# A change to a kernel

A Trainium2 kernel in Tile. Each change is traced through the code before it is run; then its result is given, and at the end why.

## The inputs

From the reference program:

~~~python
D_MODEL = 1024
BATCH = 1
SEQ = 256
DEPTH = 1
DEC_BATCH = 1
DEC_SEQ = 2048
PAST_LEN = 512
GRID_W = 64
EXPAND = 2
D_MIX = EXPAND * D_MODEL
D_SSD = D_MIX // 2
D_CONF = D_MIX - D_SSD
SSD_HEAD_DIM = 64
SSD_HEADS = D_SSD // SSD_HEAD_DIM
SSD_GROUPS = 2
HEADS_PER_GROUP = SSD_HEADS // SSD_GROUPS
D_STATE = 128
SSD_CONV_W = 5
SSD_CONV_CH = D_SSD + 2 * SSD_GROUPS * D_STATE
CHUNK = 128
N_DIR = 2
CONF_CONV_W = 31
EPS = 1e-6
I_Z = D_SSD
I_XBC = I_Z + SSD_CONV_CH
I_DT = I_XBC + N_DIR * SSD_HEADS
I_GA = I_DT + D_CONF
I_GB = I_GA + D_CONF
IN_COLS = I_GB + D_CONF
kernel_name = "hybrid_ssd_conformer_diffusion_step"
_drawn_inputs = setup_inputs
def setup_inputs(seed: int = 0) -> dict:
    key = jax.random.key(seed)
    ks = jax.random.split(key, 24)
    f32 = jnp.float32
    nrm = lambda k, shape, s: jax.random.normal(k, shape, f32) * s
    dt0 = jnp.exp(jax.random.uniform(ks[12], (DEPTH, N_DIR, SSD_HEADS), f32,
                                     np.log(1e-3).astype(np.float32), np.log(1e-1).astype(np.float32)))
    return {
        "x_prompt": nrm(ks[0], (BATCH, SEQ, D_MODEL), 1.0),
        "x_sample": nrm(ks[1], (DEC_BATCH, DEC_SEQ, D_MODEL), 1.0),
        "state_ssd": nrm(ks[2], (DEC_BATCH, DEPTH, N_DIR, SSD_HEADS, SSD_HEAD_DIM, D_STATE), 0.1),
        "c": nrm(ks[3], (DEC_BATCH, D_MODEL), 1.0),
        "c_ctx": nrm(ks[4], (D_MODEL,), 1.0),
        "w_mod": nrm(ks[5], (DEPTH, D_MODEL, 3 * D_MODEL), 0.2 * D_MODEL ** -0.5),
        "b_mod": nrm(ks[6], (DEPTH, 3 * D_MODEL), 0.02),
        "g_pre": 1.0 + nrm(ks[7], (DEPTH, D_MODEL), 0.1),
        "g_post": 1.0 + nrm(ks[8], (DEPTH, D_MODEL), 0.1),
        "w_in": nrm(ks[9], (DEPTH, D_MODEL, IN_COLS), D_MODEL ** -0.5),
        "ssd_conv_w": nrm(ks[10], (DEPTH, SSD_CONV_W, SSD_CONV_CH), SSD_CONV_W ** -0.5),
        "ssd_conv_b": nrm(ks[11], (DEPTH, SSD_CONV_CH), 0.01),
        "ssd_a_log": jnp.log(jax.random.uniform(ks[13], (DEPTH, N_DIR, SSD_HEADS), f32, 1.0, 16.0)),
        "ssd_dt_bias": dt0 + jnp.log(-jnp.expm1(-dt0)),
        "ssd_d": 1.0 + nrm(ks[14], (DEPTH, SSD_HEADS), 0.1),
        "ssd_norm_g": 1.0 + nrm(ks[15], (DEPTH, D_SSD), 0.1),
        "conf_conv_w": nrm(ks[16], (DEPTH, CONF_CONV_W, D_CONF), CONF_CONV_W ** -0.5),
        "conf_conv_b": nrm(ks[17], (DEPTH, D_CONF), 0.01),
        "conf_ln_g": 1.0 + nrm(ks[18], (DEPTH, D_CONF), 0.1),
        "conf_ln_b": nrm(ks[19], (DEPTH, D_CONF), 0.01),
        "w_out": nrm(ks[20], (DEPTH, D_MIX, D_MODEL), D_MIX ** -0.5),
    }
def setup_inputs(seed=0):
    import zlib
    import numpy as np
    out = dict(_drawn_inputs(seed))
    spreads = {}
    factors = {'state_ssd': 8.0,
     'g_post': 5.111,
     'ssd_conv_b': 3.146,
     'ssd_d': 7.882,
     'ssd_norm_g': 5.106,
     'conf_conv_b': 8.0,
     'conf_ln_g': 8.0,
     'conf_ln_b': 64.0}
    for name, (base, spread) in spreads.items():
        noise = np.random.default_rng([zlib.crc32(name.encode()), seed]).standard_normal(out[name].shape)
        drawn = base * np.exp(spread * noise) if base else spread * noise
        out[name] = __import__('jax').numpy.asarray(drawn.astype(out[name].dtype))
    for name, factor in factors.items():
        out[name] = (out[name] * factor).astype(out[name].dtype)
    return out
~~~

## The kernel

This version passes the check below.

~~~python
from contextlib import ExitStack
import concourse.bass as bass
import concourse.tile as tile
from concourse import mybir
from concourse.masks import make_identity
from concourse._compat import with_exitstack
F32 = mybir.dt.float32
F32R = mybir.dt.float32r
BF16 = mybir.dt.bfloat16
AF = mybir.ActivationFunctionType
ALU = mybir.AluOpType
MUL, ADD, SUB, MAX, MIN = ALU.mult, ALU.add, ALU.subtract, ALU.max, ALU.min
PSUM = bass.MemoryType.PSUM
DRAM = bass.MemoryType.DRAM
P = 128
D = 1024
KT = D // P
NH = 16
HD = 64
NT = 18
NCTX = 2
LAT = 2048
EPS = 1e-6
HTILES = 9
BLK = 3
BN = BLK * P
NK1 = 6
NK2 = 9
Z0, XBC0, DT0, GA0, GB0, GS0 = 0, 1024, 2560, 2592, 3616, 4640
NCT = 12
N1 = 1026
N2 = 1280
CW = 31
C_CONVW, C_CONVB, C_GPRE, C_NORMG, C_LNG, C_LNB = 0, 60, 72, 80, 88, 96
C_CONFW, C_CONFB, C_C, C_BSH, C_BSC = 104, 352, 360, 376, 384
NCOL = 392
NEG = -1.0e30
LN_FLOOR = 2.0611536181902037e-09
def merge(a, na, b, nb):
    steps, x, y = [], 0, 0
    for _ in range(na + nb):
        if y * na >= x * nb and x < na or y >= nb:
            steps.append(a)
            x += 1
        else:
            steps.append(b)
            y += 1
    return steps
def take(gen, n):
    for _ in range(n):
        yield next(gen, None)
@with_exitstack
def backbone_kernel(ctx, tc, xa, xt_in, cols, rows, wconv, conf_b, gp_row, bg_row, state0, w_mod, w_in, w_out,
                    y_ctx, y_lat, new_state):
    nc = tc.nc
    V, S, G, T, DMA = nc.vector, nc.scalar, nc.gpsimd, nc.tensor, nc.sync
    const = ctx.enter_context(tc.tile_pool(name="const", bufs=1))
    psp = ctx.enter_context(tc.tile_pool(name="psum", bufs=1, space=PSUM))
    drp = ctx.enter_context(tc.tile_pool(name="dram", bufs=1, space=DRAM))
    def bank(tag, name):
        return psp.tile([P, 512], F32, tag=tag, name=name, bufs=4)
    def dram(name, shape):
        return drp.tile(shape, F32, tag=name, name=name)
    XB = [dram(f"xb{h}", [NCT * P, n]) for h, n in ((0, N1), (1, N2))]
    HALO = dram("halo", [NCT, P, 130])
    ZS = [dram(f"zs{h}", [D, HTILES * P]) for h in range(2)]
    GL = [dram(f"gl{j}", [P, NT * P]) for j in range(KT)]
    GS = [dram(f"gs{h}", [D, HTILES * P]) for h in range(2)]
    CVC = dram("cvc", [NCTX * P, D])
    CVL = dram("cvl", [LAT, D])
    YP = [dram(f"yp{i}", [P, D]) for i in range(NT)]
    ST = [dram(f"st{i}", [P, D]) for i in range(NT)]
    LT = [dram(f"lt{h}", [HTILES * 32, P]) for h in range(2)]
    EL = [dram(f"el{h}", [HTILES * 32, P]) for h in range(2)]
    GGD = dram("ggd", [2, D])
    def xb_slice(i, c0, n):
        h = 0 if i < 8 else 1
        off = i * P if i < 2 else (258 + (i - 2) * P if i < 8 else (i - 8) * P)
        return XB[h][c0 * P:(c0 + n) * P, off:off + P].rearrange("(c p) t -> p c t", p=P)
    def chan_slice(buf, i):
        h, il = i // HTILES, i % HTILES
        return buf[h][:, il * P:(il + 1) * P].rearrange("(c p) t -> p c t", p=P)
    ident = const.tile([P, P], F32, name="ident")
    make_identity(nc, ident)
    cv = const.tile([P, NCOL], F32, name="cv")
    DMA.dma_start(cv, cols)
    nhalf = const.tile([P, 1], F32, name="nhalf")
    G.memset(nhalf, -0.5)
    ones = const.tile([P, P], F32, name="ones")
    G.memset(ones, 1.0)
    eTb = const.tile([P, NT, NH], F32, name="eTb")
    S1 = const.tile([P, 2, KT], F32, name="S1")
    SH = const.tile([P, 2, KT], F32, name="SH")
    lnq = const.tile([P, 4, KT], F32, name="lnq")
    V.tensor_scalar(lnq[:, 0, :], cv[:, C_LNG:C_LNG + 8], 0.5, None, MUL)
    V.tensor_scalar(lnq[:, 1, :], cv[:, C_LNB:C_LNB + 8], 0.5, None, MUL)
    V.tensor_scalar(lnq[:, 2, :], cv[:, C_LNG:C_LNG + 8], 0.25, None, MUL)
    V.tensor_scalar(lnq[:, 3, :], cv[:, C_LNB:C_LNB + 8], 0.25, None, MUL)
    b3 = lambda t: t.rearrange("p (h c) -> p h c", c=HD)
    bh = lambda t: t.unsqueeze(2).to_broadcast([P, 8, HD])
    def rstd_of(pool, ms, name):
        r = pool.tile([P, 1], F32, tag="rstd", name=name, bufs=4)
        G.tensor_tensor(r, ms, nhalf, ALU.pow)
        return r
    def decay_rows(dst, i, d):
        h, il = i // HTILES, i % HTILES
        r0 = il * 32 + d * NH
        for j in range(2):
            src = EL[h][r0:r0 + NH, :].rearrange("(q j) l -> j q l", j=2)[j]
            DMA.dma_start(dst[j * HD:(j + 1) * HD], src.partition_broadcast(HD))
    def state_out(d, Ssrc, pool, tag, bufs):
        for g in range(2):
            ps = bank("ss", f"so{d}{g}")
            for c in range(4):
                T.transpose(ps[:, c * P:(c + 1) * P], Ssrc[g][:, c * P:(c + 1) * P], ident)
            so = pool.tile([P, 512], F32, tag=tag, name=f"son{d}{g}", bufs=bufs)
            S.copy(so, ps)
            DMA.dma_start(new_state[d, g * 8:(g + 1) * 8].rearrange("(c h) p n -> (h p) c n", h=2),
                          so.rearrange("p (c n) -> p c n", n=P))
    def state_in(d, Sdst, st):
        DMA.dma_start(st, state0[d].rearrange("(c h) p n -> (h p) c n", h=2))
        for g in range(2):
            ps = bank("ss", f"si{d}{g}")
            for c in range(4):
                T.transpose(ps[:, c * P:(c + 1) * P], st[:, 4 * g + c, :], ident)
            S.copy(Sdst[g], ps)
    ph_h = ExitStack()
    wp = ph_h.enter_context(tc.tile_pool(name="wp", bufs=1, side="right"))
    evp = ph_h.enter_context(tc.tile_pool(name="evp", bufs=1, side="right"))
    ph_b = [ExitStack() for _ in range(BLK)]
    hps = [None] * BLK
    for b in (2, 1, 0):
        hps[b] = ph_b[b].enter_context(tc.tile_pool(name=f"hp{b}", bufs=1, side="right"))
    ph_a = ExitStack()
    pa = ph_a.enter_context(tc.tile_pool(name="pa", bufs=1))
    ph_c = ExitStack()
    cp = ph_c.enter_context(tc.tile_pool(name="cp", bufs=1, side="right"))
    def ev(name):
        return evp.tile([P, BN], F32, tag="ev", name=name, bufs=4)
    def big(name):
        return cp.tile([P, D], F32, tag="x4", name=name, bufs=3)
    def slab(name):
        return cp.tile([P, 1284], F32, tag="c5", name=name, bufs=4)
    rw = pa.tile([P, 64], F32, name="rw")
    DMA.dma_start(rw, rows[0:64].partition_broadcast(P))
    dcol = pa.tile([P, 8], F32, name="dcol")
    for j in range(2):
        DMA.dma_start(dcol[j * HD:(j + 1) * HD],
                      rows[64:80].rearrange("(q j) -> j q", j=2)[j].partition_broadcast(HD))
    nega = pa.tile([P, 32], F32, name="nega")
    S.activation(nega, rw[:, 32:64], AF.Exp)
    V.tensor_scalar(nega, nega, -1.0, None, MUL)
    triu = pa.tile([P, P], F32, name="triu")
    tril = pa.tile([P, P], F32, name="tril")
    G.affine_select(triu, ones, pattern=[[1, P]], compare_op=ALU.is_ge, fill=0.0, base=0, channel_multiplier=-1)
    G.affine_select(tril, ones, pattern=[[-1, P]], compare_op=ALU.is_ge, fill=0.0, base=0, channel_multiplier=1)
    cwh = pa.tile([P, 72], F32, name="cwh")
    V.tensor_scalar(cwh, cv[:, 0:72], 0.5, None, MUL)
    cfb2 = pa.tile([P, 8], F32, name="cfb2")
    V.tensor_scalar(cfb2, cv[:, C_CONFB:C_CONFB + 8], 2.0, None, MUL)
    wdt = pa.tile([P, KT, 32], F32, name="wdt")
    DMA.dma_start(wdt, w_in[:, DT0:DT0 + 32].rearrange("(k p) n -> p k n", p=P))
    DT = pa.tile([P, HTILES, 32], F32, name="DT")
    WB = pa.tile([P, NT, 32], F32, name="WB")
    WS = pa.tile([P, NT, 32], F32, name="WS")
    eTf = pa.tile([P, NT, NH], F32, name="eTf")
    Sf = [pa.tile([P, 512], F32, name=f"Sf{g}") for g in range(2)]
    sc = pa.tile([P, 2, 8], F32, name="sc")
    csl = cv[:, C_C:C_C + 16].rearrange("p (a k) -> p a k", k=8)
    S.activation(sc, csl, AF.Tanh, scale=0.5)
    V.tensor_scalar(sc, sc, 0.5, 0.5, MUL, ADD)
    V.tensor_tensor(sc, sc, csl, MUL)
    mps = bank("mm", "mps")
    xin = {}
    def load_x(b):
        for t in range(BLK):
            i = b * BLK + t
            xin[i] = cp.tile([P, D], F32, tag="x4", name=f"xin{i}", bufs=3)
            DMA.dma_start(xin[i], xa[i * P:(i + 1) * P, :])
    for k in range(KT):
        if k == 5:
            load_x(0)
        wm = [hps[1 + k % 2].tile([P, D], F32, tag="ab"[n], name=f"wm{k}_{n}") for n in range(2)]
        for n in range(2):
            DMA.dma_start(wm[n], w_mod[k * P:(k + 1) * P, n * D:(n + 1) * D])
        for n in range(4):
            T.matmul(mps[32 * n:32 * n + 2, :], sc[:, :, k], wm[n // 2][:, (n % 2) * 512:(n % 2 + 1) * 512],
                     start=(k == 0), stop=(k == KT - 1))
    mcol = bank("ss", "mcol")
    mrow = [slab(f"mrow{a}") for a in range(2)]
    for n in range(4):
        (V.tensor_copy if n % 2 else S.copy)(mrow[n // 2][0:2, (n % 2) * 512:(n % 2 + 1) * 512], mps[32 * n:32 * n + 2, :])
        for q in range(4):
            c = 4 * n + q
            T.transpose(mcol[:, 2 * c:2 * c + 2], mrow[n // 2][0:2, (c % 8) * P:(c % 8 + 1) * P], ident[0:2, 0:2])
    mc = mcol[:, 0:32].rearrange("p (s k a) -> p s a k", s=2, k=8)
    V.tensor_tensor(SH, mc[:, 0], cv[:, C_BSH:C_BSH + 8].unsqueeze(1).to_broadcast([P, 2, 8]), ADD)
    V.tensor_tensor(S1, mc[:, 1], cv[:, C_BSC:C_BSC + 8].unsqueeze(1).to_broadcast([P, 2, 8]), ADD)
    V.tensor_scalar(S1, S1, 1.0, None, ADD)
    V.tensor_tensor(S1, S1, cv[:, C_GPRE:C_GPRE + 8].unsqueeze(1).to_broadcast([P, 2, 8]), MUL)
    def hprep(b, out):
        hh = hps[b % 3].tile([P, KT, BN], F32R, tag="a", name=f"hh{b}")
        hl = hps[b % 3].tile([P, KT, BN], F32R, tag="b", name=f"hl{b}")
        out.append((hh, hl))
        rs = []
        if b * BLK not in xin:
            load_x(b)
        for t in range(BLK):
            i = b * BLK + t
            xt = xin.pop(i)
            junk = cp.tile([P, D], BF16, tag="junk", name=f"xj{i}", bufs=1)
            ms = evp.tile([P, 1], F32, tag="ms", name=f"ms{i}", bufs=3)
            S.activation(junk, xt, AF.Square, accum_out=ms)
            V.tensor_scalar(ms, ms, 1.0 / D, EPS, MUL, ADD)
            rs.append(rstd_of(evp, ms, f"xr{i}"))
        yield
        pr = bank("ss", f"pr{b}")
        for t in range(BLK):
            T.matmul(pr[:, t * P:(t + 1) * P], rs[t].to_broadcast([P, P]), ident, start=True, stop=True)
        pd = bank("ss", f"pd{b}")
        ts = {}
        def split(k):
            t = ts.pop(k)
            q = k % 4
            T.matmul(pd[q * 32:(q + 1) * 32, :BN], wdt[:, k, :], t, start=(k < 4), stop=(k >= 4))
            V.tensor_copy(hh[:, k, :], t)
            (V if k % 4 == 3 else G).tensor_tensor(hl[:, k, :], t, hh[:, k, :].bitcast(F32), SUB)
        for k in range(KT):
            t = ts[k] = ev(f"ht{b}_{k}")
            DMA.dma_start(t, xt_in[k * P:(k + 1) * P, b * BN:(b + 1) * BN])
            V.tensor_tensor(t, t, pr[:, :BN], MUL)
            parts = ((0, 256, 1), (256, BN, 0)) if b == 0 else ((0, BN, 0),)
            for c0, c1, a in parts:
                S.activation(t[:, c0:c1], t[:, c0:c1], AF.Identity, bias=SH[:, a, k:k + 1], scale=S1[:, a, k:k + 1])
            if k > 0:
                split(k - 1)
            yield
        split(KT - 1)
        yield
        d4 = ev(f"d4_{b}")
        S.copy(d4, pd[:, :BN])
        yield
        pt = bank("ss", f"pdt{b}")
        for t in range(BLK):
            T.transpose(pt[:, t * P:(t + 1) * P], d4[:, t * P:(t + 1) * P], ident)
        yield
        t0 = (b % BLK) * BLK
        V.tensor_reduce(DT[:, t0:t0 + BLK, :], pt[:, :BN].rearrange("p (t q h) -> p t h q", t=BLK, q=4),
                        mybir.AxisListType.X, ADD)
        yield
    def load_w(c0):
        wl = wp.tile([P, KT, P], F32R, tag="wl", name=f"wl{c0}_{len(wcols)}", bufs=3)
        wh = wp.tile([P, KT, P], F32R, tag="wh", name=f"wh{c0}_{len(wcols)}", bufs=3)
        for u in range(2):
            ks = slice(4 * u, 4 * u + 4)
            wr = wp.tile([P, 4, P], F32, tag="wr", name=f"wr{c0}_{len(wcols)}{u}", bufs=2)
            DMA.dma_start(wr, w_in[u * 512:(u + 1) * 512, c0:c0 + P].rearrange("(k p) n -> p k n", p=P))
            S.copy(wh[:, ks, :], wr)
            G.tensor_tensor(wl[:, ks, :], wr, wh[:, ks, :].bitcast(F32), SUB)
        return wh, wl
    wcols = []
    for half in range(2):
        wcols += [XBC0 + ct * P for ct in range(NCT)]
        for j in range(8):
            wcols += [GB0 + j * P, GA0 + j * P]
        wcols += [Z0 + j * P for j in range(8)] + [GS0 + j * P for j in range(8)]
    wq = []
    def next_w():
        while len(wq) < 3 and wcols:
            wq.append(load_w(wcols.pop(0)))
        return wq.pop(0)
    def mm_cm(ps, w, h):
        wh, wl = w
        hh, hl = h
        for k in range(KT):
            T.matmul(ps[:, :BN], wh[:, k, :], hh[:, k, :], start=(k == 0), stop=False)
            T.matmul(ps[:, :BN], wh[:, k, :], hl[:, k, :], start=False, stop=False)
            T.matmul(ps[:, :BN], wl[:, k, :], hh[:, k, :], start=False, stop=(k == KT - 1))
            yield
    def dt_post(half):
        n = HTILES
        sl = slice(half * n, half * n + n)
        tb = pa.tile([P, D], F32, tag="el", name=f"dtb{half}", bufs=1)
        dt = pa.tile([P, 512], F32, tag="yo", name=f"dtv{half}", bufs=1)[:, 0:n * 32].rearrange("p (i h) -> p i h", h=32)
        v = DT
        f3 = lambda t, o: t[:, o:o + n * 32].rearrange("p (i h) -> p i h", h=32)
        e, ld = WS[:, sl, :], WB[:, sl, :]
        s, q, s2 = f3(tb, 0), f3(tb, 288), f3(tb, 576)
        lc, tot, la = s, q, s2
        V.tensor_tensor(v, v, rw[:, 0:32].unsqueeze(1).to_broadcast([P, n, 32]), ADD)
        V.scalar_tensor_tensor(e, v, -1.0, v, MUL, MAX)
        S.activation(e, e, AF.Exp, scale=-1.0)
        yield
        V.tensor_scalar(s, e, 2.0, None, ADD)
        V.reciprocal(s, s)
        V.tensor_tensor(s, s, e, MUL)
        V.tensor_tensor(s2, s, s, MUL)
        V.tensor_scalar(q, s2, 1.0 / 15.0, None, MUL)
        for m in (13, 11, 9, 7, 5, 3):
            V.scalar_tensor_tensor(q, q, 1.0 / m, s2, ADD, MUL)
        V.scalar_tensor_tensor(q, q, 1.0, s, ADD, MUL)
        V.tensor_scalar(dt, v, 0.0, None, MAX)
        V.scalar_tensor_tensor(dt, q, 2.0, dt, MUL, ADD)
        V.tensor_scalar(ld, dt, LN_FLOOR, None, MAX)
        yield
        S.activation(ld, ld, AF.Ln)
        yield
        V.tensor_scalar(e, v, 20.0, 0.0, ADD, MIN)
        V.tensor_tensor(ld, ld, e, ADD)
        V.tensor_tensor(la, dt, nega.unsqueeze(1).to_broadcast([P, n, 32]), MUL)
        yield
        pc = bank("ss", f"pc{half}")
        pt = bank("ss", f"pt{half}")
        for d, mat in ((0, triu), (1, tril)):
            T.matmul(pc[:, d * n * NH:(d + 1) * n * NH], mat, la[:, :, d * NH:(d + 1) * NH], start=True, stop=True)
        T.matmul(pt[:, 0:n * 32], ones, la, start=True, stop=True)
        yield
        for d in range(2):
            V.tensor_copy(lc[:, :, d * NH:(d + 1) * NH],
                          pc[:, d * n * NH:(d + 1) * n * NH].rearrange("p (i h) -> p i h", h=NH))
        V.tensor_copy(tot, pt[:, 0:n * 32].rearrange("p (i h) -> p i h", h=32))
        V.tensor_tensor(ld, ld, lc, SUB)
        V.tensor_tensor(e, ld, tot, ADD)
        S.activation(e, e, AF.Exp)
        S.activation(eTf[:, sl, :], tot[:, :, 0:NH], AF.Exp)
        S.activation(eTb[:, sl, :], tot[:, :, NH:32], AF.Exp)
        yield
        lcf = tb[:, 0:288]
        for a in range(3):
            w = min(4, n - 4 * a) * 32
            pl = bank("ss", f"pl{half}{a}")
            T.transpose(pl[:w, 0:P], lcf[:, a * P:a * P + w], ident)
            lr = ev(f"lr{half}{a}")
            V.tensor_copy(lr[:w, 0:P], pl[:w, 0:P])
            S.activation(lr[:w, P:2 * P], pl[:w, 0:P], AF.Exp)
            DMA.dma_start(LT[half][a * P:a * P + w, :], lr[:w, 0:P])
            DMA.dma_start(EL[half][a * P:a * P + w, :], lr[:w, P:2 * P])
        yield
    def xbc_unit(half, ct, hb, tails):
        w = next_w()
        raw = slab(f"raw{half}_{ct}")
        if half == 0:
            G.memset(raw[:, 0:2], 0.0)
            G.memset(raw[:, 258:260], 0.0)
        else:
            DMA.dma_start(raw[:, 0:130], HALO[ct])
            G.memset(raw[:, 1282:1284], 0.0)
        for b in range(BLK):
            ps = bank("mm", f"xp{half}_{ct}_{b}")
            yield from mm_cm(ps, w, hb[b])
            if half == 0 and b == 0:
                S.copy(raw[:, 2:258], ps[:, 0:256])
                S.copy(raw[:, 260:388], ps[:, 256:384])
            else:
                o = (4 if half == 0 else 130) + b * BN
                S.copy(raw[:, o:o + BN], ps[:, 0:BN])
        tails.append(conv5(half, ct, raw))
    def conv5(half, ct, raw):
        n = N1 if half == 0 else N2
        a = slab(f"cva{half}_{ct}")
        S.activation(a[:, :n], raw[:, 0:n], AF.Identity, bias=cwh[:, C_CONVB + ct:C_CONVB + ct + 1],
                     scale=cwh[:, ct * 5:ct * 5 + 1])
        if half == 0:
            DMA.dma_start(HALO[ct], raw[:, 1026:1156])
        yield
        for t in range(1, 5):
            V.scalar_tensor_tensor(a[:, :n], raw[:, t:t + n], cwh[:, ct * 5 + t:ct * 5 + t + 1], a[:, :n], MUL, ADD)
        yield
        S.activation(raw[:, :n], a[:, :n], AF.Tanh)
        yield
        V.scalar_tensor_tensor(a[:, :n], raw[:, :n], 1.0, a[:, :n], ADD, MUL)
        DMA.dma_start(XB[half][ct * P:(ct + 1) * P, :], a[:, :n])
        yield
    def xbc_phase(half, hb, prep, dtp):
        tails = []
        def tail_step():
            if tails and next(tails[0], 0) == 0:
                tails.pop(0)
                if tails:
                    next(tails[0], 0)
        first = [xbc_unit(half, ct, hb, tails) for ct in range(2)]
        for b in range(BLK):
            for u in first:
                for _ in range(8):
                    next(u)
                    if b < BLK - 1:
                        next(prep, None)
        for u in first:
            next(u, None)
        m = 0
        for _ in chain(xbc_unit(half, ct, hb, tails) for ct in range(2, NCT)):
            m += 1
            if m % 5 == 0:
                tail_step()
            if m % 14 == 7:
                next(dtp, None)
        while tails:
            tail_step()
            next(dtp, None)
        for _ in dtp:
            pass
    def gab_unit(half, j, hb):
        wb = next_w()
        wa = next_w()
        for b in range(BLK):
            pg = bank("mm", f"gb{half}_{j}_{b}")
            yield from mm_cm(pg, wb, hb[b])
            th = ev(f"gth{half}_{j}_{b}")
            S.activation(th, pg[:, :BN], AF.Tanh, scale=0.5)
            pa_ = bank("mm", f"ga{half}_{j}_{b}")
            yield from mm_cm(pa_, wa, hb[b])
            V.scalar_tensor_tensor(th, th, 1.0, pa_[:, :BN], ADD, MUL)
            o = (half * BLK + b) * BN
            DMA.dma_start(GL[j][:, o:o + BN], th)
    def silu_unit(half, c0, dst, j, hb):
        w = next_w()
        for b in range(BLK):
            ps = bank("mm", f"sp{half}_{c0}_{j}_{b}")
            yield from mm_cm(ps, w, hb[b])
            th = ev(f"sth{half}_{c0}_{j}_{b}")
            S.activation(th, ps[:, :BN], AF.Tanh, scale=0.5)
            V.scalar_tensor_tensor(th, th, 1.0, ps[:, :BN], ADD, MUL)
            DMA.dma_start(dst[half][j * P:(j + 1) * P, b * BN:(b + 1) * BN], th)
    def gate_rows():
        acc = [slab(f"gacc{a}") for a in range(2)]
        for k in range(KT):
            wg = big(f"wg{k}")
            DMA.dma_start(wg, w_mod[k * P:(k + 1) * P, 2 * D:3 * D])
            for a in range(2):
                if k == 0:
                    V.tensor_scalar(acc[a][:, :D], wg, sc[:, a, 0:1], None, MUL)
                else:
                    V.scalar_tensor_tensor(acc[a][:, :D], wg, sc[:, a, k:k + 1], acc[a][:, :D], MUL, ADD)
            yield
        br = [slab("bgr0")[0:1, :D], slab("bgr1")[0:1, :D]]
        DMA.dma_start(br[0], bg_row)
        DMA.dma_start(br[1], gp_row)
        for a in range(2):
            for n in range(2):
                ps = bank("ss", f"gp{a}{n}")
                cs = slice(n * 512, (n + 1) * 512)
                T.matmul(ps[0:1, :], ones[:, 0:1], acc[a][:, cs], start=True, stop=True)
                o = big(f"gr{a}{n}")[0:1, :512]
                V.tensor_tensor(o, ps[0:1, :], br[0][:, cs], ADD)
                V.tensor_tensor(o, o, br[1][:, cs], MUL)
                DMA.dma_start(GGD[a:a + 1, cs], o)
        yield
    def ctx_conv(j):
        g = big(f"cg{j}")
        G.memset(g[:, 0:15], 0.0)
        G.memset(g[:, 271:286], 0.0)
        DMA.dma_start(g[:, 15:271], GL[j][:, 0:256])
        yield
        acc = g[:, 512:768]
        w0 = C_CONFW + j * CW
        V.tensor_scalar(acc, g[:, 0:256], cv[:, w0:w0 + 1], cfb2[:, j:j + 1], MUL, ADD)
        for t in range(1, CW):
            V.scalar_tensor_tensor(acc, g[:, t:t + 256], cv[:, w0 + t:w0 + t + 1], acc, MUL, ADD)
            if t % 6 == 0:
                yield
        ps = bank("ss", f"cps{j}")
        for t in range(2):
            T.transpose(ps[:, t * P:(t + 1) * P], acc[:, t * P:(t + 1) * P], ident)
        o = g[:, 768:1024]
        S.mul(o, ps[:, :256], 0.5)
        DMA.dma_start(CVC[:, j * P:(j + 1) * P].rearrange("(t p) c -> p t c", p=P),
                      o.rearrange("p (t c) -> p t c", c=P))
        yield
    def lat_conv(j, lp, kbuf):
        cbb = lp.tile([P, HD], F32, tag="cbb", name=f"cbb{j}", bufs=2)
        for h in range(2):
            c0 = j * P + h * 64
            DMA.dma_start(cbb[h * 64:(h + 1) * 64], conf_b[c0:c0 + 64].partition_broadcast(64))
        kd = lp.tile([P, 32, 32], F32, tag="kd", name=f"kd{j}", bufs=1)
        for c4 in range(4):
            src = bass.AP(tensor=wconv.tensor, offset=(j * 4 + c4) * 64 * 32, ap=[[32, 32], [1, 1024]])
            DMA.dma_start(kd[c4 * 32:(c4 + 1) * 32].rearrange("p r g -> p (r g)"), src)
        x = lp.tile([P, 32, 64], F32, tag="cx", name=f"cx{j}", bufs=1)
        src = GL[j][:, 256:].rearrange("(g c) (r w) -> c r g w", c=4, w=64)
        for c4 in range(4):
            DMA.dma_start(x[c4 * 32:(c4 + 1) * 32], src[c4])
        def expand(u):
            kt = kbuf[u % 2]
            for c4 in range(4):
                rs = slice(c4 * 32, (c4 + 1) * 32)
                src = kd[rs].rearrange("p r (h u q) -> u p h q r", h=2, u=4)[u]
                for h in range(2):
                    eng = S.copy if c4 % 2 else V.tensor_copy
                    eng(kt[rs, h * 4:(h + 1) * 4, rs], src[:, h])
        vt = lp.tile([P, 32, HD], F32, tag="cvv", name=f"cvv{j}", bufs=1)
        yield
        expand(0)
        yield
        for u in range(4):
            kt = kbuf[u % 2]
            ps = bank("ss", f"cp{j}_{u}")
            for q in range(4):
                for h in range(2):
                    T.matmul(ps[h * 64:(h + 1) * 64, q * P:(q + 1) * P], x[:, h * 16 + u * 4 + q, :], kt[:, h * 4 + q, :],
                             start=True, stop=True)
            if u < 3:
                expand(u + 1)
            yield
            V.scalar_tensor_tensor(vt[:, ::-1, u * 16:(u + 1) * 16].rearrange("p r c -> p c r"),
                                   ps.rearrange("p (c r) -> p c r", r=32), 0.5,
                                   cbb[:, u * 16:(u + 1) * 16].unsqueeze(2).to_broadcast([P, 16, 32]), MUL, ADD)
        for h in range(2):
            c0 = j * P + h * 64
            DMA.dma_start(CVL[:, c0:c0 + 64].rearrange("(r w) c -> w r c", w=64), vt[h * 64:(h + 1) * 64])
        yield
    def pass_a(i):
        half, il = i // HTILES, i % HTILES
        xT = pa.tile([P, 8, P], F32, tag="xT", name=f"xT{i}", bufs=1)
        DMA.dma_start(xT, xb_slice(i, 0, 8))
        bc = pa.tile([P, 4, P], F32, tag="bc", name=f"bc{i}", bufs=2)
        DMA.dma_start(bc, xb_slice(i, 8, 4))
        el = None
        if i != 0:
            el = pa.tile([P, 8, P], F32, tag="el", name=f"el{i}", bufs=1)
            decay_rows(el, i, 0)
        E = {}
        def load_lb(g, hq):
            for d in range(2):
                lb = pa.tile([P, 4, P], F32, tag=f"lb{d}", name=f"lb{i}{g}{hq}{d}", bufs=4)
                r0 = il * 32 + d * NH + g * 8 + hq * 4
                DMA.dma_start(lb.rearrange("p h l -> p (h l)"),
                              LT[half][r0:r0 + 4, :].rearrange("h l -> (h l)").partition_broadcast(P))
                E[g, hq, d] = lb
        def mask(g, hq):
            for d in range(2):
                sg = 1 - 2 * d
                G.affine_select(E[g, hq, d], E[g, hq, d], pattern=[[0, 4], [sg, P]], compare_op=ALU.is_ge, fill=NEG,
                                base=0, channel_multiplier=-sg)
        def decay(g, hq):
            for d in range(2):
                lb = E[g, hq, d]
                c = d * NH + g * 8 + hq * 4
                for h in range(4):
                    S.activation(lb[:, h, :], lb[:, h, :], AF.Exp, bias=WB[:, i, c + h:c + h + 1])
        def mix(g, hq):
            a = E[g, hq, 0]
            V.tensor_tensor(a, a, E[g, hq, 1], ADD)
            V.tensor_tensor(a, a, cb[:, g, :].unsqueeze(1).to_broadcast([P, 4, P]), MUL)
        xt, px, py, pst, po = {}, {}, {}, {}, {}
        def x_in(g):
            px[g] = bank("ss", f"px{i}{g}")
            for c in range(4):
                T.transpose(px[g][:, c * P:(c + 1) * P], xT[:, 4 * g + c, :], ident)
        def x_out(g):
            xt[g] = pa.tile([P, 512], F32, tag="xt", name=f"xt{i}{g}", bufs=2)
            S.copy(xt[g], px[g])
        xw = {}
        def weigh(g):
            for d in range(2):
                xw[g, d] = pa.tile([P, 512], F32, tag="xw", name=f"xw{i}{g}{d}", bufs=2)
                c = d * NH + g * 8
                V.tensor_tensor(b3(xw[g, d]), b3(xt[g]), bh(WS[:, i, c:c + 8]), MUL)
        def diag(g, hq):
            if hq == 0:
                py[g] = bank("ss", f"py{i}{g}")
            for t in range(4):
                h = hq * 4 + t
                j, q = h % 2, h // 2
                T.matmul(py[g][j * HD:(j + 1) * HD, q * P:(q + 1) * P], xt[g][:, h * HD:(h + 1) * HD],
                         E[g, hq, 0][:, t, :], start=True, stop=True)
        def off(g):
            if i != 0:
                po[g] = bank("ss", f"po{i}{g}")
                for q in range(4):
                    T.matmul(po[g][:, q * P:(q + 1) * P], Sf[g][:, q * P:(q + 1) * P], bc[:, 2 + g, :],
                             start=True, stop=True)
        def state(g, d):
            pst[g, d] = bank("ss", f"pst{i}{g}{d}")
            T.matmul(pst[g, d], bt[:, g, :], xw[g, d], start=True, stop=True)
        def carry(g):
            if i != 0:
                G.tensor_tensor(b3(Sf[g]), b3(Sf[g]), bh(eTf[:, i, g * 8:(g + 1) * 8]), MUL)
                w = pa.tile([P, 4, P], F32, tag="yo", name=f"yo{i}{g}", bufs=1)
                V.tensor_tensor(w, po[g].rearrange("p (q l) -> p q l", l=P), el[:, 4 * g:4 * g + 4, :], MUL)
                po[g] = w
                V.tensor_tensor(Sf[g], Sf[g], pst[g, 0], ADD)
            else:
                V.tensor_copy(Sf[g], pst[g, 0])
        def keep(g):
            sb = pa.tile([P, 512], F32, tag="sb", name=f"sb{i}{g}", bufs=1)
            S.copy(sb, pst[g, 1])
            DMA.dma_start(ST[i][:, g * 512:(g + 1) * 512], sb)
        yg = {}
        def skip(g):
            yg[g] = pa.tile([P, 4, P], F32, tag="yg", name=f"yg{i}{g}", bufs=2)
            G.tensor_tensor(yg[g], xT[:, 4 * g:4 * g + 4, :],
                            dcol[:, 4 * g:4 * g + 4].unsqueeze(2).to_broadcast([P, 4, P]), MUL)
        def close(g):
            y = yg[g]
            V.tensor_tensor(y, y, py[g].rearrange("p (q l) -> p q l", l=P), ADD)
            if i != 0:
                G.tensor_tensor(y, y, po[g], ADD)
            DMA.dma_start(YP[i][:, g * 512:(g + 1) * 512], y.rearrange("p q l -> p (q l)"))
        load_lb(0, 0)
        yield
        pb = bank("ss", f"pb{i}")
        for g in range(2):
            T.transpose(pb[:, g * P:(g + 1) * P], bc[:, g, :], ident)
        for g in range(2):
            T.matmul(pb[:, (2 + g) * P:(3 + g) * P], bc[:, g, :], bc[:, 2 + g, :], start=True, stop=True)
        x_in(0)
        mask(0, 0)
        load_lb(0, 1)
        yield
        bt = pa.tile([P, 2, P], F32, tag="bt", name=f"bt{i}", bufs=1)
        cb = pa.tile([P, 2, P], F32, tag="cb", name=f"cb{i}", bufs=1)
        S.copy(bt, pb[:, 0:256])
        S.copy(cb, pb[:, 256:512])
        x_out(0)
        decay(0, 0)
        x_in(1)
        mask(0, 1)
        load_lb(1, 0)
        yield
        weigh(0)
        mix(0, 0)
        x_out(1)
        decay(0, 1)
        mask(1, 0)
        skip(0)
        load_lb(1, 1)
        yield
        diag(0, 0)
        off(0)
        state(0, 0)
        mix(0, 1)
        decay(1, 0)
        mask(1, 1)
        skip(1)
        yield
        diag(0, 1)
        state(0, 1)
        carry(0)
        weigh(1)
        mix(1, 0)
        decay(1, 1)
        yield
        diag(1, 0)
        off(1)
        state(1, 0)
        keep(0)
        close(0)
        mix(1, 1)
        yield
        diag(1, 1)
        state(1, 1)
        carry(1)
        yield
        keep(1)
        close(1)
        yield
        if i == NCTX - 1:
            state_out(0, Sf, pa, "yo", 1)
            state_in(0, Sf, big("sti0").rearrange("p (q n) -> p q n", n=P))
            yield
    def scan(tiles):
        gens = [pass_a(i) for i in tiles]
        live, t = [], 0
        while gens or live:
            if gens and t % 6 == 0:
                live.append(gens.pop(0))
            for g in list(live):
                if next(g, 0) == 0:
                    live.remove(g)
            t += 1
            yield
    def interleave(blocks, side, n):
        done = 0
        total = len(side)
        for a, _ in enumerate(blocks):
            want = min(total, -(-total * (a + 1) // n))
            while done < want:
                next(side[done], None)
                done += 1
        while done < total:
            next(side[done], None)
            done += 1
    def chain(gens):
        for g in gens:
            yield from g
    def run(gen):
        for _ in gen:
            pass
    def post(half, nb):
        return chain([gab_unit(half, j, hb) for j in range(8)] + [silu_unit(half, Z0, ZS, j, hb) for j in range(8)]
                     + [silu_unit(half, GS0, GS, j, hb) for j in range(nb)])
    hb = []
    run(hprep(0, hb))
    xbc_phase(0, hb, chain([hprep(1, hb), hprep(2, hb)]), dt_post(0))
    extra = chain([gate_rows()] + [ctx_conv(j) for j in range(8)])
    interleave(post(0, 6), merge(scan(range(8)), 51, extra, 9 + 8 * 7), 90 * 8)
    hb2 = []
    last = [silu_unit(0, GS0, GS, 6, hb), silu_unit(0, GS0, GS, 7, hb)]
    prep = hprep(3, hb2)
    for b in range(BLK):
        for u in last:
            for _ in range(8):
                next(u)
                if b > 0:
                    next(prep, None)
    for u in last:
        run(u)
    run(prep)
    hb = hb2
    xbc_phase(1, hb, chain([hprep(4, hb), hprep(5, hb)]), dt_post(1))
    ph_c.close()
    ph_l = ExitStack()
    lp = ph_l.enter_context(tc.tile_pool(name="lp", bufs=1, side="right"))
    kbuf = [lp.tile([P, 8, P], F32, name=f"kbuf{u}") for u in range(2)]
    for u in range(2):
        G.memset(kbuf[u], 0.0)
    blocks = post(1, 5)
    extra = chain([lat_conv(j, lp, kbuf) for j in range(8)])
    sc_ = scan(range(8, NT))
    run(take(blocks, 32))
    interleave(take(blocks, 32), [sc_] * 4, 32)
    interleave(take(blocks, 70 * 8), merge(sc_, 59, extra, 8 * 6), 70 * 8)
    run(sc_)
    run(extra)
    ph_l.close()
    ph_a.close()
    ph_1 = ExitStack()
    wo1 = ph_1.enter_context(tc.tile_pool(name="wo1", bufs=1))
    p0 = ph_1.enter_context(tc.tile_pool(name="p0", bufs=1))
    WH, WL = {}, {}
    def load_wo(k, pool):
        wl = pool.tile([P, D], F32R, name=f"wol{k}", tag=f"wol{k}")
        wh = pool.tile([P, D], F32R, name=f"woh{k}", tag=f"woh{k}")
        wr = p0.tile([P, D], F32, tag=("yh", "yl")[k % 2], name=f"wst{k}", bufs=2)
        DMA.dma_start(wr, w_out[k * P:(k + 1) * P, :])
        if k < 8:
            g = cv[:, C_NORMG + k:C_NORMG + k + 1]
            S.activation(wh, wr, AF.Copy, scale=g)
            V.scalar_tensor_tensor(wl, wr, g, wh.bitcast(F32), MUL, SUB)
        else:
            S.copy(wh, wr)
            (G if k % 2 else V).tensor_tensor(wl, wr, wh.bitcast(F32), SUB)
        WH[k], WL[k] = wh, wl
    y8 = lambda t: t.rearrange("p (q l) -> p q l", l=P)
    Sb = [p0.tile([P, 512], F32, name=f"Sb{g}") for g in range(2)]
    def ytile(name):
        return p1.tile([P, 8, P], F32, tag="y", name=name, bufs=2)
    def ssd_pre(i, first):
        ct = p0.tile([P, 2, P], F32, tag="ct", name=f"ct{i}", bufs=1)
        DMA.dma_start(ct, xb_slice(i, 10, 2))
        y = ytile(f"y{i}")
        DMA.dma_start(y.rearrange("p q l -> p (q l)"), YP[i])
        z = p1.tile([P, 8, P], F32, tag="z", name=f"z{i}", bufs=1)
        DMA.dma_start(z, chan_slice(ZS, i))
        if not first:
            el = p1.tile([P, 8, P], F32, tag="el", name=f"elb{i}", bufs=1)
            decay_rows(el, i, 1)
        for g in range(2):
            gs = slice(4 * g, 4 * g + 4)
            st = p1.tile([P, 512], F32, tag="st", name=f"stl{i}{g}", bufs=1)
            DMA.dma_start(st, ST[i][:, g * 512:(g + 1) * 512])
            if not first:
                po = bank("ss", f"qo{i}{g}")
                for q in range(4):
                    T.matmul(po[:, q * P:(q + 1) * P], Sb[g][:, q * P:(q + 1) * P], ct[:, g, :], start=True, stop=True)
                V.tensor_tensor(el[:, gs, :], el[:, gs, :], y8(po), MUL)
                V.tensor_tensor(y[:, gs, :], y[:, gs, :], el[:, gs, :], ADD)
                G.tensor_tensor(b3(Sb[g]), b3(Sb[g]), bh(eTb[:, i, g * 8:(g + 1) * 8]), MUL)
                G.tensor_tensor(Sb[g], Sb[g], st, ADD)
            else:
                V.tensor_copy(Sb[g], st)
        V.tensor_tensor(y, y, z, MUL)
        S.activation(z, y, AF.Square)
        G.tensor_tensor(z[:, 0:4, :], z[:, 0:4, :], z[:, 4:8, :], ADD)
        G.tensor_tensor(z[:, 0:2, :], z[:, 0:2, :], z[:, 2:4, :], ADD)
        G.tensor_tensor(z[:, 0, :], z[:, 0, :], z[:, 1, :], ADD)
        return y, z
    def ssd_norm(i, yz):
        y, z = yz
        pm = bank("ss", f"pm{i}")
        T.matmul(pm[:, 0:1], z[:, 0, :], ones[:, 0:1], start=True, stop=True)
        ms = p1.tile([P, 1], F32, tag="ms", name=f"yms{i}", bufs=2)
        V.tensor_scalar(ms, pm[:, 0:1], 1.0 / D, 4.0 * EPS, MUL, ADD)
        r = rstd_of(p1, ms, f"yr{i}")
        return y, r, pm
    def ssd_scale(i, yrp):
        y, r, pm = yrp
        T.matmul(pm[:, P:2 * P], r.to_broadcast([P, P]), ident, start=True, stop=True)
        V.tensor_tensor(y, y, pm[:, P:2 * P].unsqueeze(1).to_broadcast([P, 8, P]), MUL)
        return ssd_hl(i, y)
    def ssd_hl(i, y):
        yh = p0.tile([P, 8, P], F32R, tag="yh", name=f"yh{i}", bufs=2)
        yl = p0.tile([P, 8, P], F32R, tag="yl", name=f"yl{i}", bufs=2)
        S.copy(yh, y)
        V.tensor_tensor(yl, y, yh.bitcast(F32), SUB)
        return yh, yl
    for k in range(6):
        load_wo(k, wo1)
        run(take(blocks, 6))
    state_in(1, Sb, p0.tile([P, 8, P], F32, tag="yl", name="sti1", bufs=2))
    p1 = ph_1.enter_context(tc.tile_pool(name="p1", bufs=1))
    order = list(range(NT - 1, NCTX - 1, -1)) + [1, 0]
    gg = {}
    def load_gg(a):
        t = p3.tile([P, D], F32, tag="gg", name=f"gg{a}", bufs=1)
        DMA.dma_start(t, GGD[a].partition_broadcast(P))
        gg[a] = t
    def conf_pre(i):
        n = p2.tile([P, D], F32, tag="cn", name=f"cn{i}", bufs=1)
        DMA.dma_start(n, CVC[i * P:(i + 1) * P, :] if i < 2 else CVL[(i - 2) * P:(i - 1) * P, :])
        bs = p2.tile([P, 12], F32, tag="bs", name=f"bs{i}", bufs=2)
        for h in range(2):
            V.bn_stats(bs[:, 6 * h:6 * h + 6], n[:, h * 512:(h + 1) * 512])
        mv = p2.tile([P, 2], F32, tag="mv", name=f"mv{i}", bufs=2)
        V.bn_aggr(mv, bs)
        V.tensor_scalar(mv[:, 1:2], mv[:, 1:2], EPS, None, ADD)
        r = rstd_of(p2, mv[:, 1:2], f"cr{i}")
        V.tensor_scalar(n, n, mv[:, 0:1], r, SUB, MUL)
        return n
    def conf_act(i, n):
        gs = p2.tile([P, 8, P], F32, tag="gs", name=f"gsl{i}", bufs=1)
        DMA.dma_start(gs, chan_slice(GS, i))
        v = p2.tile([P, 8, P], F32, tag="v", name=f"v{i}", bufs=1)
        for g in range(2):
            ps = bank("ss", f"ct{i}{g}")
            th = p2.tile([P, 4, P], F32, tag="th", name=f"th{i}{g}", bufs=1)
            for c in range(4):
                k = 4 * g + c
                T.transpose(ps[:, c * P:(c + 1) * P], n[:, k * P:(k + 1) * P], ident)
            for c in range(4):
                k = 4 * g + c
                pc = ps[:, c * P:(c + 1) * P]
                S.activation(th[:, c, :], pc, AF.Tanh, bias=lnq[:, 1, k:k + 1], scale=lnq[:, 0, k:k + 1])
                V.tensor_scalar(v[:, k, :], pc, lnq[:, 2, k:k + 1], lnq[:, 3, k:k + 1], MUL, ADD)
            o = slice(4 * g, 4 * g + 4)
            V.scalar_tensor_tensor(v[:, o, :], th, 1.0, v[:, o, :], ADD, MUL)
            V.tensor_tensor(v[:, o, :], v[:, o, :], gs[:, o, :], MUL)
        return v
    def conf_hl(i, v):
        ph = p2.tile([P, 8, P], F32R, tag="ph", name=f"ph{i}", bufs=1)
        pl = p2.tile([P, 8, P], F32R, tag="pl", name=f"pl{i}", bufs=1)
        S.copy(ph, v)
        V.tensor_tensor(pl, v, ph.bitcast(F32), SUB)
        return ph, pl
    def out_part(pso, hl, k0, k1):
        a, b = hl
        for k in range(k0, k1):
            for m, (lhs, w) in enumerate(((a, WH[k]), (a, WL[k]), (b, WH[k]))):
                for n in range(2):
                    T.matmul(pso[n], lhs[:, k % 8, :], w[:, n * 512:(n + 1) * 512],
                             start=(k == 0 and m == 0), stop=(k == 15 and m == 2))
    def finish(i, pso):
        x = p3.tile([P, D], F32, tag="xr", name=f"xr{i}", bufs=1)
        DMA.dma_start(x, xa[i * P:(i + 1) * P, :])
        o = p3.tile([P, D], F32, tag="o", name=f"o{i}", bufs=1)
        ms = p3.tile([P, 2], F32, tag="ms2", name=f"oms{i}", bufs=2)
        for n in range(2):
            S.activation(o[:, n * 512:(n + 1) * 512], pso[n], AF.Square, accum_out=ms[:, n:n + 1])
        V.tensor_tensor(ms[:, 0:1], ms[:, 0:1], ms[:, 1:2], ADD)
        V.tensor_scalar(ms[:, 0:1], ms[:, 0:1], 1.0 / D, EPS, MUL, ADD)
        r = rstd_of(p3, ms[:, 0:1], f"or{i}")
        g = gg[1 if i < NCTX else 0]
        for n in range(2):
            cs = slice(n * 512, (n + 1) * 512)
            V.scalar_tensor_tensor(o[:, cs], pso[n], r, g[:, cs], MUL, MUL)
        V.tensor_tensor(o, o, x, ADD)
        dst = y_ctx[i * P:(i + 1) * P, :] if i < NCTX else y_lat[(i - NCTX) * P:(i - NCTX + 1) * P, :]
        DMA.dma_start(dst, o)
    pso = {}
    def banks(i):
        pso[i] = [bank("mm", f"op{i}_{q}") for q in range(2)]
    i = order[0]
    wo2 = ph_1.enter_context(tc.tile_pool(name="wo2", bufs=1))
    run(take(blocks, 6))
    yz = ssd_pre(i, False)
    run(take(blocks, 6))
    load_wo(6, wo2)
    run(blocks)
    last = [silu_unit(1, GS0, GS, j, hb) for j in range(5, 8)]
    for b in range(BLK):
        for u in last:
            run(take(u, 8))
        if b == 0:
            yr = ssd_norm(i, yz)
            ph_b[0].close()
            wo3 = ph_1.enter_context(tc.tile_pool(name="wo3", bufs=1))
            for k in range(7, 10):
                load_wo(k, wo3)
        if b == 1:
            yh = ssd_scale(i, yr)
            ph_b[1].close()
            p2 = ph_1.enter_context(tc.tile_pool(name="p2", bufs=1))
            n = conf_pre(i)
    for u in last:
        run(u)
    v = conf_act(i, n)
    ph_b[2].close()
    ph_h.close()
    p3 = ph_1.enter_context(tc.tile_pool(name="p3", bufs=1))
    wo4 = ph_1.enter_context(tc.tile_pool(name="wo4", bufs=1, side="right"))
    for k in range(10, 16):
        load_wo(k, wo4)
    load_gg(0)
    yz = ssd_pre(order[1], False)
    for a, i in enumerate(order):
        nxt = order[a + 1] if a + 1 < NT else None
        pt = conf_hl(i, v)
        banks(i)
        out_part(pso[i], yh, 0, 3)
        if nxt is not None:
            n = conf_pre(nxt)
        out_part(pso[i], yh, 3, 8)
        out_part(pso[i], pt, 8, 10)
        if nxt is not None:
            yr = ssd_norm(nxt, yz)
            v = conf_act(nxt, n)
        out_part(pso[i], pt, 10, 12)
        if nxt is not None:
            yh = ssd_scale(nxt, yr)
        out_part(pso[i], pt, 12, 16)
        if a + 2 < NT:
            yz = ssd_pre(order[a + 2], order[a + 2] == NCTX - 1)
        if i == 1:
            load_gg(1)
        finish(i, pso[i])
    state_out(1, Sb, p1, "st", 1)
    ph_1.close()
_SHAPES = [((NCTX * P, D), "float32"), ((LAT, D), "float32"), ((2, NH, HD, P), "float32")]
def kernel(**inputs):
    import numpy as np
    import concourse.bacc as _bacc
    from concourse.bass_utils import run_bass_kernel_spmd as _run
    a = {k: np.asarray(v) for k, v in inputs.items()}
    chan = lambda v, n: v.reshape(n, P).T
    cols = np.concatenate(
        [
            a["ssd_conv_w"][0].T.reshape(NCT, P, 5).transpose(1, 0, 2).reshape(P, NCT * 5),
            chan(a["ssd_conv_b"][0], NCT),
            chan(a["g_pre"][0], 8),
            chan(a["ssd_norm_g"][0], 8),
            chan(a["conf_ln_g"][0], 8),
            chan(a["conf_ln_b"][0], 8),
            a["conf_conv_w"][0].T.reshape(8, P, CW).transpose(1, 0, 2).reshape(P, 8 * CW),
            chan(a["conf_conv_b"][0], 8),
            chan(a["c"][0], 8),
            chan(a["c_ctx"], 8),
            chan(a["b_mod"][0, :D], 8),
            chan(a["b_mod"][0, D:2 * D], 8),
        ],
        axis=1,
    )
    wpad = np.zeros((D, 64), a["conf_conv_w"].dtype)
    wpad[:, 16:16 + CW] = a["conf_conv_w"][0].T
    wconv = wpad.reshape(8, 32, 4, 64).transpose(0, 2, 3, 1)
    xa = np.concatenate([a["x_prompt"][0], a["x_sample"][0]], axis=0)
    arrays = {
        "xa": xa,
        "xt": xa.T,
        "cols": cols,
        "rows": np.concatenate([a["ssd_dt_bias"][0].reshape(-1), a["ssd_a_log"][0].reshape(-1), a["ssd_d"][0]]),
        "wconv": wconv,
        "conf_b": a["conf_conv_b"][0],
        "gp_row": a["g_post"],
        "bg_row": a["b_mod"][:, 2 * D:],
        "state0": a["state_ssd"][0, 0],
        "w_mod": a["w_mod"][0],
        "w_in": a["w_in"][0],
        "w_out": a["w_out"][0],
    }
    arrays = {f"in_{k}": np.ascontiguousarray(v) for k, v in arrays.items()}
    nc = _bacc.Bacc("TRN2", target_bir_lowering=False, num_devices=1)
    args = [nc.dram_tensor(k, v.shape, mybir.dt.from_np(v.dtype), kind="ExternalInput").ap() for k, v in arrays.items()]
    for i, (shape, dtype) in enumerate(_SHAPES):
        args.append(nc.dram_tensor(f"out_{i}", shape, mybir.dt.from_np(np.dtype(dtype)), kind="ExternalOutput").ap())
    with tile.TileContext(nc) as tc:
        backbone_kernel(tc, *args)
    r = _run(nc, [arrays], core_ids=[0])
    o = [r.results[0][f"out_{i}"] for i in range(3)]
    return o[0].reshape(1, NCTX * P, D), o[1].reshape(1, LAT, D), o[2].reshape(1, 1, 2, NH, HD, P)
~~~

## The check

Each version is built for the chip and then run in the instruction-level simulator with its race detector on. The run must end, and the outputs must be finite and agree with the reference within bounds. A version can fail by a data race, a semaphore race, a deadlock, NaN or inf, wrong values, a read of memory that it has not written, or a refusal by the build. The simulator fills memory that was never written with NaN and refuses most reads of bytes that still belong to an earlier tile. Tile gives a tile its slot at its first write; tiles of one tag take their slots in the order in which the code first writes them, while other ready work may be reordered; a deadlock over slots is found when the kernel is built.

## Change 1, to the kernel above

~~~diff
--- before.py
+++ after.py
@@ -24,8 +24,7 @@
 HTILES = 9
 BLK = 3
 BN = BLK * P
-NK1 = 6
-NK2 = 9
+NF = 3
 Z0, XBC0, DT0, GA0, GB0, GS0 = 0, 1024, 2560, 2592, 3616, 4640
 NCT = 12
 N1 = 1026
@@ -140,7 +139,7 @@
     def big(name):
         return cp.tile([P, D], F32, tag="x4", name=name, bufs=3)
     def slab(name):
-        return cp.tile([P, 1284], F32, tag="c5", name=name, bufs=4)
+        return cp.tile([P, 1284], F32, tag="c5", name=name, bufs=5)
     rw = pa.tile([P, 64], F32, name="rw")
     DMA.dma_start(rw, rows[0:64].partition_broadcast(P))
     dcol = pa.tile([P, 8], F32, name="dcol")
@@ -208,9 +207,8 @@
         for t in range(BLK):
             i = b * BLK + t
             xt = xin.pop(i)
-            junk = cp.tile([P, D], BF16, tag="junk", name=f"xj{i}", bufs=1)
             ms = evp.tile([P, 1], F32, tag="ms", name=f"ms{i}", bufs=3)
-            S.activation(junk, xt, AF.Square, accum_out=ms)
+            S.activation(xt, xt, AF.Square, accum_out=ms)
             V.tensor_scalar(ms, ms, 1.0 / D, EPS, MUL, ADD)
             rs.append(rstd_of(evp, ms, f"xr{i}"))
         yield
@@ -254,7 +252,7 @@
         for u in range(2):
             ks = slice(4 * u, 4 * u + 4)
             wr = wp.tile([P, 4, P], F32, tag="wr", name=f"wr{c0}_{len(wcols)}{u}", bufs=2)
-            DMA.dma_start(wr, w_in[u * 512:(u + 1) * 512, c0:c0 + P].rearrange("(k p) n -> p k n", p=P))
+            (nc.scalar if len(wcols) < 4 else DMA).dma_start(wr, w_in[u * 512:(u + 1) * 512, c0:c0 + P].rearrange("(k p) n -> p k n", p=P))
             S.copy(wh[:, ks, :], wr)
             G.tensor_tensor(wl[:, ks, :], wr, wh[:, ks, :].bitcast(F32), SUB)
         return wh, wl
@@ -378,7 +376,7 @@
                 tails.pop(0)
                 if tails:
                     next(tails[0], 0)
-        first = [xbc_unit(half, ct, hb, tails) for ct in range(2)]
+        first = [xbc_unit(half, ct, hb, tails) for ct in range(NF)]
         for b in range(BLK):
             for u in first:
                 for _ in range(8):
@@ -387,8 +385,9 @@
                         next(prep, None)
         for u in first:
             next(u, None)
+        tail_step()
         m = 0
-        for _ in chain(xbc_unit(half, ct, hb, tails) for ct in range(2, NCT)):
+        for _ in chain(xbc_unit(half, ct, hb, tails) for ct in range(NF, NCT)):
             m += 1
             if m % 5 == 0:
                 tail_step()
~~~

### Trace

1. The diff, hunk by hunk.
 - Constants: `NK1` and `NK2` go, `NF = 3` comes.
 - `slab`: tag `c5` in pool `cp` grows from 4 to 5 buffers of [128, 1284] fp32.
 - `hprep`: the bf16 tile `junk` goes, and the Square writes over `xt` (tag `x4`), still with `accum_out=ms`.
 - `load_w`: the `wr` load is issued from `nc.scalar` when `len(wcols) < 4`.
 - `xbc_phase`: `first` holds 3 units instead of 2.
 - `xbc_phase`: one `tail_step()` is added before the chain, which now starts at `ct = NF`.

2. Names. Does anything still use `NK1` or `NK2`? No printed line outside the constants does. `NF` is not rebound in the kernel. `range(NF)` and `range(NF, NCT)` cover 0..2 and 3..11, so all 12 channel tiles are built once, in order, matching the order of `wcols`.

3. Space, in bytes per partition padded to 32, while `cp` is open.
 - `const`: 512+1568+32+512+1152+64+64+128 = 4032.
 - `pa` singles: 256+32+128+512+512+288+32+1024+1152+2304+2304+1152+4096+64 = 13856.
 - `pa` tags: el 4096, yo 2048, xT 4096, bc 4096, lb0 8192, lb1 8192, xt 4096, xw 4096, sb 2048, yg 4096, bt 1024, cb 1024 = 47104.
 - `wp`: 12288+12288+4096 = 28672. `evp`: 6144+96+128 = 6368. Three `hp` pools: 3 × 24576 = 73728.
 - `cp` now: x4 12288, plus c5 at 5136 padded to 5152, times 5 = 25760, giving 38048.
 - Sum: 4032+60960+28672+6368+73728+38048 = 211808. The Trainium skill's SBUF page gives 224 KiB less 16 KiB of descriptor scratch, about 208 KiB. It fits by about 1,000. With `junk` kept, 2048 more would have overrun, so its removal is needed. The later pools open after `ph_c.close()` and do not change.

4. In-place Square. Does anything read `xt` afterwards? `xt = xin.pop(i)` removes the only handle, and the normalised path reads `xt_in` from DRAM instead. The instruction reads each element before writing that same address, both fp32, so the access pattern has no shifted overlap. `accum_out` sums the fp32 results per the Trainium skill's activation-table page, so the previous bf16 output rounding never entered `ms`. The next `x4` tile takes its slot after this accessor, an edge that the scheduler carries.

5. Unit timing in `first`. Each unit yields 8 times per block, 24 in all. In b = 0 there are 24 calls of `next(u)`, each followed by `next(prep)`. `hprep` yields 1+8+1+1+1+1 = 13 times. Is `hb[1]` complete when b = 1 begins? `hprep(1)` is finished at call 13 of 24. Its successor starts at call 14, appends `hb[2]`, and its last `split` falls at call 23. Thus both are written before b = 1. All 26 calls fall within 48, so `DT` is filled before `dtp` first advances at m = 7. In half 1 the same counts apply to `hprep(4)` and `hprep(5)`, whose `hp1` and `hp2` slots were last read by the old half's units, all traced earlier.

6. Weights with three open units. `wh` and `wl` have 3 buffers. Unit 0 loads w0, w1, w2 and takes w0. Unit 1 requests w3, unit 2 requests w4. Can w3 block what frees w0? w3's `S.copy(wh...)` needs w0 released, which needs unit 0's matmuls of b = 1 and 2. Those need `hb`, an `mm` bank and `raw`, none of which needs w3. Units 0..2 use exactly w0..w2, which hold the three slots; unit 3 is the first reader of w3. `wr` holds w3's two halves meanwhile, and w4's halves queue behind them. No cycle appears.

7. `mm` banks, 4 of them. In b = 0 three are taken. Unit 0's first call of b = 1 emits the copy out of its b = 0 bank and then takes the fourth. Unit 1's next bank can use the one unit 0 copied. Each release depends only on an `S.copy` into an already written `raw`. Each unit takes its own bank for each block, so no accumulation group of these units shares a bank with another.

8. Slabs, 5 slots. After `next(u, None)` for each unit, `tails` is conv0, conv1, conv2. The added `tail_step()` gets `None` from conv0, not 0, having first written cva0. First writes run raw0, raw1, raw2, cva0, raw3 (start of unit 3): five slots. Then at m = 5, 10, 15, 20 conv0 goes on, and at m = 20 it ends and cva1 is written. Are slots available? raw0 and cva0 have all accessors behind them; raw1, raw2, raw3 are held: three of five.
 - m = 25: raw4, with raw2 and raw3 waiting and conv1 able to finish.
 - m = 40: cva2, with raw2, raw3, raw4 waiting.
 - m = 49: raw5. m = 60: cva3. m = 120: cva6, whose raw6 was appended at 97. m = 121: raw8.
 - m = 200: cva10, appended at 193. m = 216: unit 11 ends and the `while tails` loop drains the rest.
 Each convolution costs 20 counts of m against a unit's 24, so the backlog shrinks. The slots come from a free pool, so raw2 outliving cva1 does no harm.

9. Data of the tails. `HALO[ct]` is written from `raw[:, 1026:1156]`; the block copies fill to 4 + 1152 = 1156 and the two memsets fill 0:2 and 258:260. Convolution reads with t = 4 end at 1030 in half 0 and 1284 in half 1, where the memset covers 1282:1284. All `XB` rows that a `scan` reads are written before that `scan` is traced. `dtp` gets 15 calls (m = 7 to 203) and then the closing `for`, enough for its few yields.

10. Scalar-queue load. `wcols.pop(0)` runs before the test, so lengths 3, 2, 1, 0 select the last four weight tiles. A plain fp32 copy is legal from ACT. Could ACT wait on itself? The `wr` slot's earlier readers are an `S.copy` issued before it and a GpSimd subtraction that needs only that earlier copy. The completion wait before the following `S.copy` is generated from the tile's write. DMA completion on another queue does not rely on queue order, which the Trainium skill's DMA page says is absent.

11. Weighing. `gate_rows` needs four slabs of five. No fault was met. The riskiest places are the roughly 1,000 bytes of remaining SBUF and the slab sequence with three raws open; step 3's sum and cva0 being written before raw3 with all of conv0 completable close them. The forecast is a pass, with slight doubt about unseen allocator reserves.

Verdict before the run: it passes the check (chance of passing: 88 in 100).

### Result

The version passed the check.

## Why change 1 passed

A near version deadlocked:

~~~text
DeadlockException: Deadlock detected!
Tile wg3_2091 (needed by I-2092, InstDMACopy from kernel.py::427) is waiting for a slot of tag 'x4' of pool 'cp' (bufs=3); all of that tag's slots are held by wg0_1925, wg1_1950, wg2_2016.
Tile cva0_0_896 (needed by I-897, InstActivation from kernel.py::360) is waiting for a slot of tag 'c5' of pool 'cp' (bufs=4); all of that tag's slots are held by raw0_0_413, raw0_1_528, raw0_2_625, raw0_3_877.
Tile wr2176_780_1343 (needed by I-1344, InstDMACopy from kernel.py::256) is waiting for a slot of tag 'wr' of pool 'wp' (bufs=2); all of that tag's slots are held by wr2048_790_1211, wr2048_791_1215.
[cut]
~~~

From that version to this one:

~~~diff
--- before.py
+++ after.py
@@ -140,5 +140,5 @@
         return cp.tile([P, D], F32, tag="x4", name=name, bufs=3)
     def slab(name):
-        return cp.tile([P, 1284], F32, tag="c5", name=name, bufs=4)
+        return cp.tile([P, 1284], F32, tag="c5", name=name, bufs=5)
     rw = pa.tile([P, 64], F32, name="rw")
     DMA.dma_start(rw, rows[0:64].partition_broadcast(P))
@@ -208,7 +208,6 @@
             i = b * BLK + t
             xt = xin.pop(i)
-            junk = cp.tile([P, D], BF16, tag="junk", name=f"xj{i}", bufs=1)
             ms = evp.tile([P, 1], F32, tag="ms", name=f"ms{i}", bufs=3)
-            S.activation(junk, xt, AF.Square, accum_out=ms)
+            S.activation(xt, xt, AF.Square, accum_out=ms)
             V.tensor_scalar(ms, ms, 1.0 / D, EPS, MUL, ADD)
             rs.append(rstd_of(evp, ms, f"xr{i}"))
@@ -387,4 +386,5 @@
         for u in first:
             next(u, None)
+        tail_step()
         m = 0
         for _ in chain(xbc_unit(half, ct, hb, tails) for ct in range(NF, NCT)):
~~~

The `c5` slabs could break most easily. With `NF = 3`, `raw0_0`, `raw0_1` and `raw0_2` are first written before any convolution.

In the near version, unit 3 also writes `raw0_3` before the first `tail_step()` at m = 5. Four slots are then held by four raws. `raw0_0` is released only after `conv5` has read it, and the `S.activation` that reads it writes `cva0_0`, which needs a fifth slot. The message names that wait. The waits on `wr2176_780` and `wg3` are likely knock-on.

Here `tail_step()` stands before the chain, so the order is raw0, raw1, raw2, cva0, raw3, and `bufs=5` holds all five. All of conv0 can then run, and it is traced complete at m = 15, before cva1 at m = 20. Later peaks also stay at five: raw1, raw2, raw3, cva1 and raw4 at m = 25, then raw2, raw3, raw4, cva2 and raw5 at m = 49. Either edit alone may break this cycle; not run.

The fifth slab costs 5152 bytes, and dropping `junk` returns 2048. The total is 211808 of about 212,800; keeping `junk` would give 213856. The deciding rule is first-write order within a tag and release after the last access; the first-write order comes from the check's statement, the held slots from the message.

The trace in hindsight. The forecast was right. Step 8 decided it: it lists the first writes, puts cva0 before raw3, and follows the slots to the drain, with counts that recompute (conv0 ends at m = 20, raw4 at 25, cva10 at 200 after raw10 was appended at 193). Step 3's sum of 211808 bytes also recomputes, leaving about 1,000. One clause is false: step 10 says that the GpSimd subtraction needs only the earlier copy, but it also writes `wl`, whose slot must first be freed by the matmuls of an earlier weight tile. The build found no cycle there, so the verdict stands. The pass settles the doubt in step 11 about allocator reserves, and the build finding no cycle settles steps 6 and 7 for the weight slots and banks. No step rested on left-out lines. It settles nothing about a chip.

To carry over. When more producer units are opened before their consumers start, list the first writes of the shared tag and check that the consumer's own output tile gets a slot while every open producer tile is still held. Add up the pool bytes for any slot added.
